# A change to a kernel

A Trainium2 kernel in raw Bass. Each change is traced through the code before it is run; then its result is given, and at the end why.

## The inputs

From the reference program:

~~~python
D_MODEL = 1024
BATCH = 1
SEQ = 512
DEPTH = 1
DEC_BATCH = 8
DEC_SEQ = 4
PAST_LEN = 4096
PAGE_SIZE = 128
N_META = 16
D_CONV = D_MODEL // 2
CONV_W = 31
N_HEADS = 8
HEAD_DIM = 64
D_ATTN = N_HEADS * HEAD_DIM
IDX_HEADS = 8
IDX_DIM = 64
TOP_K_MAX = 256
N_BUCKETS = 32
MAX_EXACT = N_BUCKETS // 2
REL_MAX_DIST = 128
D_FF = 2816
FFN_CONV_W = 3
Q_BLOCK = 64
EPS = 1e-6
ATTN_SCALE = HEAD_DIM ** -0.5
IDX_SCALE = (IDX_HEADS * IDX_DIM) ** -0.5
N_IN = 2 * D_CONV + 3 * D_ATTN + IDX_HEADS * IDX_DIM + IDX_DIM + IDX_HEADS + 2 * D_MODEL
kernel_name = 'hybrid_conformer_dsa_convffn_step'
_drawn_inputs = setup_inputs
def setup_inputs(seed: int = 0) -> dict:
    key = jax.random.key(seed)
    ks = jax.random.split(key, 32)
    n_pages = PAST_LEN // PAGE_SIZE
    n_used = DEC_BATCH * n_pages
    n_pool = n_used + n_used // 4
    def nrm(k, shape, s):
        return jax.random.normal(k, shape, jnp.float32) * s
    return {
        'x_prompt': nrm(ks[0], (BATCH, SEQ, D_MODEL), 1.0),
        'x_sample': nrm(ks[1], (DEC_BATCH, DEC_SEQ, D_MODEL), 1.0),
        'cache_k': nrm(ks[2], (DEPTH, n_pool, PAGE_SIZE, N_HEADS, HEAD_DIM), 1.0),
        'cache_v': nrm(ks[3], (DEPTH, n_pool, PAGE_SIZE, N_HEADS, HEAD_DIM), 1.0),
        'cache_idx_k': nrm(ks[4], (DEPTH, n_pool, PAGE_SIZE, IDX_DIM), 1.0),
        'page_table': jax.random.permutation(ks[5], n_pool)[:n_used].reshape(DEC_BATCH, n_pages).astype(jnp.int32),
        'state_conv': nrm(ks[6], (DEPTH, DEC_BATCH, CONV_W - 1, D_CONV), 0.5),
        'state_ffn_conv': nrm(ks[7], (DEPTH, DEC_BATCH, FFN_CONV_W - 1, D_FF), 1.0),
        'meta_tokens': nrm(ks[8], (N_META, D_MODEL), 1.0),
        'g_attn_norm': 1.0 + nrm(ks[9], (DEPTH, D_MODEL), 0.02),
        'w_in': nrm(ks[10], (DEPTH, D_MODEL, N_IN), D_MODEL ** -0.5),
        'conv_w': nrm(ks[11], (DEPTH, CONV_W, D_CONV), CONV_W ** -0.5),
        'conv_b': nrm(ks[12], (DEPTH, D_CONV), 0.02),
        'conv_ln_g': 1.0 + nrm(ks[13], (DEPTH, D_CONV), 0.02),
        'conv_ln_b': nrm(ks[14], (DEPTH, D_CONV), 0.02),
        'w_a_out': nrm(ks[15], (DEPTH, D_CONV, D_MODEL), D_CONV ** -0.5),
        'q_norm_g': 1.0 + nrm(ks[16], (DEPTH, HEAD_DIM), 0.02),
        'k_norm_g': 1.0 + nrm(ks[17], (DEPTH, HEAD_DIM), 0.02),
        'rel_bias': nrm(ks[18], (N_BUCKETS, N_HEADS), 0.5),
        'w_b_out': nrm(ks[19], (DEPTH, D_ATTN, D_MODEL), D_ATTN ** -0.5),
        'w_o': nrm(ks[20], (DEPTH, D_MODEL, D_MODEL), D_MODEL ** -0.5),
        'g_ffn_norm': 1.0 + nrm(ks[21], (DEPTH, D_MODEL), 0.02),
        'w_up': nrm(ks[22], (DEPTH, D_MODEL, 2 * D_FF), D_MODEL ** -0.5),
        'ffn_conv_w': nrm(ks[23], (DEPTH, FFN_CONV_W, D_FF), FFN_CONV_W ** -0.5),
        'ffn_conv_b': nrm(ks[24], (DEPTH, D_FF), 0.02),
        'w_down': nrm(ks[25], (DEPTH, D_FF, D_MODEL), D_FF ** -0.5),
    }
def setup_inputs(seed=0):
    import zlib
    import numpy as np
    out = dict(_drawn_inputs(seed))
    spreads = {}
    factors = {'conv_b': 4.132,
     'conv_ln_g': 6.946,
     'conv_ln_b': 8.0,
     'q_norm_g': 8.0,
     'k_norm_g': 8.15,
     'g_ffn_norm': 2.707,
     'ffn_conv_b': 5.733,
     'rel_bias': 3.137}
    for name, (base, spread) in spreads.items():
        noise = np.random.default_rng([zlib.crc32(name.encode()), seed]).standard_normal(out[name].shape)
        drawn = base * np.exp(spread * noise) if base else spread * noise
        out[name] = __import__('jax').numpy.asarray(drawn.astype(out[name].dtype))
    for name, factor in factors.items():
        out[name] = (out[name] * factor).astype(out[name].dtype)
    return out
~~~

## The kernel

This version passes the check below. Parts that the changes do not touch are left out, as marked.

~~~python
from contextlib import ExitStack
import numpy as np
import concourse.bass as bass
from concourse import mybir
# ... lines 5 to 10 stand in the diff
ACT = mybir.ActivationFunctionType
AX = mybir.AxisListType
D_MODEL, SEQ, DEC_BATCH, DEC_SEQ = 1024, 512, 8, 4
PAST_LEN, PAGE_SIZE, N_META = 4096, 128, 16
D_CONV, CONV_W, N_HEADS, HEAD_DIM = 512, 31, 8, 64
IDX_DIM, TOP_K, N_BUCKETS, REL_MAX_DIST = 64, 256, 32, 128
D_FF, FFN_CONV_W, EPS = 2816, 3, 1e-6
ATTN_SCALE = HEAD_DIM ** -0.5
IDX_SCALE = (N_HEADS * IDX_DIM) ** -0.5
NS = DEC_BATCH * DEC_SEQ
NPR = SEQ + N_META
T = NS + NPR
HALF = T // 2
P = 128
NT = -(-T // P)
ROWS = [min(P, T - P * r) for r in range(NT)]
KM = D_MODEL // P
KC = D_CONV // P
# ... lines 29 to 31 left out
BIG = 1e30
NPAGE = PAST_LEN // PAGE_SIZE
SUB = P // NPAGE
JT = PAST_LEN // P
SEGS = 4
REACH = 480
TOEP = REACH + P
# ... lines 39 to 48 left out
def _pack_layout():
    at = 0
# ... lines 51 to 62 left out
def shape_constants():
# ... lines 64 to 83 left out
    row, key = np.arange(NS)[:, None], np.arange(NS)[None, :]
# ... lines 85 to 99 left out
    toep = np.zeros((N_BUCKETS + 1, TOEP + P - 1), np.float32)
# ... lines 101 to 107 left out
    return pack, toep, new
class InOrder:
    def __init__(self, engine, own):
        self.engine, self.own, self.count = engine, own, {}
    def __call__(self, instruction, sem=None, free=False):
# ... lines 113 to 126 left out
def build_in(nc, IN, OUT, ctx):
    def sem(name):
        return ctx.enter_context(nc.semaphore(name))
    def scratch(name, shape, dt=F32):
        return nc.dram_tensor(name, shape, dt, kind="Internal").ap()
    top = [16512]
    def region(nbytes):
        at = top[0]
        top[0] += -(-nbytes // 32) * 32
        assert top[0] <= 229368, top[0]
        return at
    class Place:
# ... lines 139 to 145 stand in the diff
            return t
    fixed = Place(region(16128), 16128)
    XN = region(KM * T * 4)
    WR = region(2 * 16384)
    LONG = region(17920 + 10240 + 11232 + 33600)
    QKT, VN, IDX, ATT = LONG, LONG + 17920, LONG + 28160, LONG + 39392
    M1 = region(KM * T * 4)
    SGB = region(KM * T * 4)
    SEL = region(4 * T * 4)
# ... lines 155 to 157 left out
    g64 = fixed("g64", [P, 2, HEAD_DIM])
# ... lines 159 to 173 left out
    ident, ones = C("ident"), C("ones")
    conv_col = cols[:, 0:KC * 34].rearrange("p (c k) -> p c k", k=34)
# ... lines 176 to 181 left out
    qT, kT = q("qT", [P, KC, T]), q("kT", [P, KC, T])
    vnat = Place(VN, 10240)("vnat", [P, NT, 512])
# ... lines 184 to 188 left out
    q = Place(ATT, 33600)
    xnat = q("xnat", [P, NT, D_MODEL])
    xjunk = q("xjunk", [P, D_MODEL])
    q = Place(M1, 2 * KM * T * 4)
    rows_conv, rows_ffn, rows_norm = q("rows_conv", [34, D_CONV]), q("rows_ffn", [4, D_FF]), q("rows_norm", [2, D_MODEL])
    toep_hot, toep_row = q("toep_hot", [N_BUCKETS + 1, TOEP + P - 1]), q("toep_row", [N_HEADS, TOEP + P - 1])
    q = Place(ATT, 33600)
    kraw = q("kraw", [P, JT * IDX_DIM])
    kselT = [q(f"kselT{i}", [P, JT // 2, P]) for i in range(2)]
    prod = q("prod", [P, JT, NS])
    qis = q("qis", [P, DEC_BATCH, 2, NS])
    wB = q("wB", [P, DEC_BATCH, N_HEADS * DEC_SEQ])
    q = Place(ATT, 33600)
    gluT = q("gluT", [P, KC, GLU_T])
    hT = q("hT", [P, KC, T])
# ... lines 204 to 206 left out
    q = Place(ATT, 33600)
    toep = q("toep", [P, N_HEADS, TOEP])
    pr = [q(f"pr{i}", [P, T]) for i in range(2)]
    pT = q("pT", [P, NT, P])
    hotk = [q("hotk0", [N_BUCKETS, DEC_SEQ, TOP_K + NS])]
    psnew = q("psnew", [NS, P])
    q = Place(M1, KM * T * 4)
    m1 = q("m1", [P, KM, T])
    sgb = Place(SGB, KM * T * 4)("sgb", [P, KM, T])
    x2T = Place(SGB, KM * T * 4)("x2T", [P, KM, T])
    q = Place(M1, 2 * KM * T * 4)
    q = Place(SGB, KM * T * 4)
# ... lines 219 to 224 stand in the diff
    tapped = [nc.alloc_sbuf_tensor_at(f"tapped{i}", [P, T], F32, offset=at) for i, at in enumerate((SA + 8448 + CONV_W * P * 4, IDX + (NT - 1) * T * 4))]
    HOT = P // 2
    q = Place(IDX, 11232)
    hot_a, hot_b = [q("hot_a0", [P, HOT, 16], F16)], [q("hot_b0", [P, HOT, 48], F16)]
    q = Place(SA, 26700)
    hot_a.append(q("hot_a1", [P, HOT, 16], F16))
    hot_b.append(q("hot_b1", [P, HOT, 48], F16))
    q = Place(SA, 26700)
    segS = q("segS", [P, 1024 + NS])
    junk = q("junk", [P, 1024 + NS])
    qdup = nc.alloc_sbuf_tensor_at("qdup", [NS, N_HEADS, 2, IDX_DIM], F32, offset=q.at)
# ... lines 236 to 239 left out
    q = Place(SA, 26700)
# ... lines 241 to 243 left out
    q = Place(XN, KM * T * 4)
# ... lines 245 to 250 left out
    q = Place(WR + 16384, 16384)
    tokB = [q(f"tokB{i}", [N_BUCKETS, 4 * TOP_K]) for i in range(2)]
    hotk.append(q("hotk1", [N_BUCKETS, DEC_SEQ, TOP_K + NS]))
    hi_at, lo_at = Place(XN, KM * T * 4), Place(M1, KM * T * 4)
    xnH, xnL = hi_at("xnH", [P, KM, T], F32R), lo_at("xnL", [P, KM, T], F32R)
    wraw, wlo, whi = [], [], []
    for i in range(3):
        at = LONG + 16384 * i
# ... lines 259 to 261 left out
    q = Place(SEL, 4 * T * 4 + 26700)
    atail = q("atail", [P, NF, 18])
    fst = q("fst", [P, NF, 16])
    ychunk = [nc.alloc_sbuf_tensor_at(f"ychunk{i}", [P, NT, P], F32, offset=q.at + NT * P * 4 * i) for i in range(2)]
# ... lines 266 to 270 left out
    spots += [q.at + tile * i for i in range((q.end - q.at) // tile)]
# ... lines 272 to 284 left out
    oT = qT
    def st(a, n=1):
        return stat[:, a:a + n]
    ws = stat[:, 0:NT * 8].rearrange("p (r h) -> p r h", h=8)
    ssq, rms = st(40, 8), st(48, 8)
    rm2, rm3 = st(56, 8), st(64, 8)
    offj = st(72, JT)
    thr_need = st(104, 2 * NS)
# ... lines 293 to 299 stand in the diff
    G = [nc.alloc_psum_tensor(f"G{i}", [P, 2, 512], F32) for i in range(2)]
    TB = nc.alloc_psum_tensor("TB", [P, 2, 512], F32)
    UB = nc.alloc_psum_tensor("UB", [P, 2, 512], F32)
    w_in = IN["w_in"][0].rearrange("(k p) n -> p k n", p=P)
    w_up = IN["w_up"][0].rearrange("(k p) n -> p k n", p=P)
    w_dn = IN["w_down"][0].rearrange("(k p) n -> p k n", p=P)
# ... lines 306 to 311 left out
    blocks.append(("ya", KC, D_MODEL, [(0, D_MODEL, IN["w_a_out"][0].rearrange("(k p) n -> p k n", p=P))]))
    blocks.append(("yb", KC, D_MODEL, [(0, D_MODEL, IN["w_b_out"][0].rearrange("(k p) n -> p k n", p=P))]))
# ... lines 314 to 321 left out
    def fview(buf, i):
        k, n, _ = fblocks[i]
# ... lines 324 to 328 left out
    products += [(k, c) for c in range(KC) for k in ("a", "g")]
    products += [("ga", n) for n in range(4, KM)] + [("cv", c) for c in range(2)] + [(k, n) for k in ("gb", "ya") for n in range(KM)]
    products += [("at", a) for a in range(NT * N_HEADS)]
# ... lines 332 to 341 left out
    for key in products:
        if key[0] not in ("at", "cv", "ua", "ub", "dn"):
# ... lines 344 to 349 left out
    g_ready, g_freed = sem("g_ready"), [sem("g_freed0"), sem("g_freed1")]
    s_pack, s_rows, s_misc = sem("s_pack"), sem("s_rows"), sem("s_misc")
    s_x = [sem(f"s_x{r}") for r in range(NT)]
    s_out = sem("s_out")
    s_y = [sem("s_y0"), sem("s_y1")]
    names = """cols_ready cols_done toep_ready toep_done toep_scr toep_loaded x_sq x_scaled x_trans xn_done qk_nat
# ... lines 356 to 364 stand in the diff
        hot_page dve_tap pool_tap pool_product diag_w_ready diag_used qis_clear""".split()
    S = {n: sem(n) for n in names}
    k_stored = [sem("k_stored0"), sem("k_stored1")]
    s_kraw = sem("s_kraw")
    s_tok = [sem("s_tok0"), sem("s_tok1")]
    s_qb = [sem(f"s_qb{i}") for i in range(4)]
# ... lines 371 to 375 left out
    scr_toep = scratch("scr_toep", [N_HEADS, TOEP + P - 1])
# ... lines 377 to 387 left out
    def tiles(r):
        return P * r, ROWS[r]
    def att_tile(r):
        t0, n = tiles(r)
        first = max(t0, NS)
        return first, t0 + n - first, t0 + n - NS, REACH - (first - NS)
# ... lines 394 to 403 left out
    def freed(eng, key):
        eng.wait_ge(g_freed[turn[key] % 2], turn[key] // 2 + 1)
    def bank(key):
        return G[turn[key] % 2], (g_freed[turn[key] % 2], turn[key] // 2 + 1)
# ... lines 408 to 413 left out
    COMPARE = 32
# ... lines 415 to 431 left out
    def out_rows(eng, prompt, decode, src, done, which):
        for r in which:
# ... lines 434 to 437 left out
            else:
                a = P * r - NS
                eng.dma_start(prompt[a:a + ROWS[r]], x[0:ROWS[r]]).then_inc(done, 16)
# ... lines 441 to 453 left out
    def _(sp):
        sp.dma_start(pack[:, :], IN["c_pack"]).then_inc(s_pack, 16)
        for dst, src in ((rows_norm[0:1, :], IN["g_attn_norm"]), (rows_norm[1:2, :], IN["g_ffn_norm"]),
# ... lines 457 to 460 left out
            sp.dma_start(dst, src).then_inc(s_rows, 16)
        for i in range(SUB):
            sp.dma_start(page_i[i::SUB, :], IN["page_table"].rearrange("b n -> n b"), allow_slow_non_contiguous=True).then_inc(s_misc, 16)
        for i, name in enumerate(("q_norm_g", "k_norm_g")):
            sp.dma_start(g64[:, i, :], bass.AP(IN[name].tensor, 0, [[0, P], [1, HEAD_DIM]])).then_inc(s_misc, 16)
        def lists(b):
            sp.wait_ge(S["list_ready"], 2 * (b + 1))
            sp.dma_start(scr_row[b].rearrange("(q a c) -> a q c", q=4, a=16), row_list[:, :, :]).then_inc(S["list_stored"], 16)
            sp.dma_start(scr_tok[b].rearrange("(q a c) -> a q c", q=4, a=16), tok_list[:, :, :]).then_inc(S["list_stored"], 16)
            sp.wait_ge(S["list_stored"], 32 * (b + 1))
            sp.dma_start(gather_row[:, b, :], scr_row[b].rearrange("(x p) -> p x", p=P), allow_slow_non_contiguous=True).then_inc(S["list_loaded"], 16)
        for i, (name, k, n, parts) in enumerate(blocks):
# ... lines 473 to 475 left out
            if name == "yb":
                conv_done(sp)
                sp.wait_ge(S["prompt_mask"], NT - 1)
                sp.wait_ge(S["nat_trans"], 3 * NT)
                for buf in range(2):
                    sp.wait_ge(k_stored[buf], 16 * (4 - 2 * buf))
                sp.wait_ge(s_out, 16 * 2 * (NT + 1))
                sp.wait_ge(S["q_stored"], 16)
                for t in range(NS):
                    if t >= 4:
                        sp.wait_ge(S["qk_done"], t - 3)
                    sp.dma_start(qB[:, t % 4, :], bass.AP(scr_q.tensor, t * 512, [[0, P], [1, 512]])).then_inc(s_qb[t % 4], 16)
# ... lines 488 to 494 stand in the diff
                ready(sp, ("yb", 0))
                sp.dma_start(fstn[:, :], IN["state_ffn_conv"][0].rearrange("b e c -> (b e) c")).then_inc(S["fst_loaded"], 16)
            if i >= 2:
                sp.wait_ge(g_ready, last_use[blocks[i - 2][0]] + 1)
            for a, b, src in parts:
                sp.dma_start(ring(i, k, n)[:, :, a:b], src).then_inc(w_loaded[i % 2], 16)
        ready(sp, ("yb", KM - 1))
        for i, (k, n, parts) in enumerate(fblocks):
            if 3 <= i < NF + 3:
                ready(sp, ("ub", i - 3))
            elif i >= NF + 3 and (i - 3 - NF) % 2:
                ready(sp, ("dn", (i - 3 - NF) // 2))
            elif i >= NF + 3:
                sp.wait_ge(S["dn_half"], (i - 3 - NF) // 2 + 1)
            for a, b, src in parts:
                sp.dma_start(fview(wraw, i)[:, :, a:b], src).then_inc(f_loaded[i % 3], 16)
    @block.tensor
    def _(pe):
        def begin(key):
# ... lines 514 to 516 left out
            if key[0] not in ("at", "cv", "ua", "ub", "dn"):
                at = block_at[block_of(key)]
                pe.wait_ge(w_loaded[at % 2], loads_at[at])
# ... lines 520 to 522 left out
        def natural(key, n):
            r = key[1]
            t0, rows = tiles(r)
# ... lines 526 to 594 left out
        for r in range(NT):
# ... lines 596 to 598 left out
            pe.transpose(TB[:, 1, 0:rows], kinat[0:rows, r, 0:2 * IDX_DIM], ident[0:rows, 0:rows]).then_inc(S["t1_ready"], 1)
# ... lines 600 to 633 left out
        for h in range(N_HEADS):
            lo = 64 * (h % 2)
# ... lines 636 to 646 left out
        for i in range(4 * N_HEADS):
            r, h = 1 + i // N_HEADS, i % N_HEADS
            t0, rows, seen, _ = att_tile(r)
            if i >= 2:
                pe.wait_ge(S["pi_relu"], i - 1)
            buf, lo = (TB, UB)[i % 2], 64 * (h % 2)
# ... lines 653 to 704 left out
        for i in range(2 * KC):
            if i >= 1:
                pe.wait_ge(S["st_done"], i)
            pe.transpose(TB[:, 0, 0:120], stn[:, i // KC, (i % KC) * P:(i % KC + 1) * P], ident[0:120, 0:120]).then_inc(S["st_ready"], 1)
        taps_done = [0]
        def conv_taps(count):
            for _ in range(count):
# ... lines 712 to 715 left out
                half, at = divmod(k, TAPS_A)
# ... lines 717 to 730 left out
        pe.wait_ge(S["st_done"], 2 * KC)
# ... lines 732 to 743 left out
        pe.wait_ge(S["st_done"], 2 * KC)
        freed(pe, ("a", KC - 1))
        for i, (a, b, _) in enumerate(CONV_ROWS):
            if i >= 1:
                pe.wait_ge(S["cvo_done"], i)
            for c in range(KC):
                last = pe.transpose(TB[0:b - a, 0, c * P:(c + 1) * P], gluT[:, c, a:b], ident)
            last.then_inc(S["cvo_ready"], 1)
        for n in range(4):
            transposed(("gb", n), KM, 512, (n % 4) * P, xnT)
        for stage in range(2):
            if stage == 0:
                conv_done(pe)
            else:
                pe.wait_ge(S["ln_sq"], KC)
            for i, (a, b) in enumerate(halves()):
                for c in range(KC):
                    src = hT[:, c, a:b] if stage == 0 else gluT[:, c, a:b]
                    last = pe.matmul(UB[:, i, 0:b - a], ones, src, start=(c == 0), stop=(c == KC - 1))
            last.then_inc(S["ln_mm"], 1)
            for n in range(4 + 2 * stage, 6 + 2 * stage):
                transposed(("gb", n), KM, 512, (n % 4) * P, xnT)
        pe.wait_ge(S["silu_done"], KC)
        for n in range(KM):
            transposed(("ya", n), KC, D_MODEL, n * P, hT)
        def logits(a):
# ... lines 770 to 790 stand in the diff
                                    ident[0:rows, 0:rows])
            last.then_inc(S["at_trans"], 1)
        def weighted_sum(a):
# ... lines 794 to 813 stand in the diff
            if bb == 0 and g:
                pe.wait_ge(S["pv_masked"], g)
            for qq in range(DEC_SEQ):
                i = DEC_SEQ * bb + qq
                last = pe.matmul(UB[:, 1, 0:TOP_K + NS], relpad[:, 120 - 8 * i:248 - 8 * i], hotk[b % 2][:, qq, :],
                                 start=(i == 0), stop=(i == 15))
            last.then_inc(S["hotk_used"], 1)
        def group_logits(g):
            rows = slice(g * P, (g + 1) * P)
            pe.wait_ge(S["qk_done"], 16 * (g + 1))
            if g:
                pe.wait_ge(S["ov_done"], g)
            for c in range(2):
                pe.transpose(TB[:, 1, c * P:(c + 1) * P], lgat[:, g, c, :], ident)
            pe.transpose(TB[:, 1, 256:288], lnew[:, rows], ident[0:NS, 0:NS])
            pe.matmul(TB[:, 1, 300:301], C("spread", NS)[:, rows], nold[0:NS], start=True, stop=True)
            pe.matmul(TB[:, 1, 304:336], C("spread", NS)[:, rows], newneg[:, :], start=True, stop=True).then_inc(S["grp_lt"], 1)
        def group_probs(g):
            pe.wait_ge(S["grp_prob"], g + 1)
            for c in range(2):
                pe.transpose(TB[:, 1, c * P:(c + 1) * P], lts[:, c * P:(c + 1) * P], ident)
            pe.transpose(TB[0:NS, 1, 256:384], lts[:, 256:288], ident).then_inc(S["grp_pt"], 1)
        def values_sum(i):
            g, il = i // 16, i % 16
            if il == 0:
                pe.wait_ge(S["grp_ptd"], g + 1)
                pe.matmul(UB[:, 1, :], psnew[:, :], vnat[0:NS, 0, :], start=True, stop=False, skip_group_check=True).then_inc(S["new_used"], 1)
            buf, arrived, count = value_buffer(i)
            pe.wait_ge(arrived, count)
            at = 32 * (il // 4)
            for c in range(2):
                last = pe.matmul(UB[at:at + 32, 1, :], psT[:, c, il, :], buf[:, c, :], start=False, stop=(il == 15 and c == 1), skip_group_check=True)
            last.then_inc(S["pv_used"], 1)
        def group_out(g):
            pe.wait_ge(S["pv_masked"], g + 1)
            for c in range(KC):
                last = pe.matmul(TB[:, 1, c * 16:(c + 1) * 16], ovm[:, c * P:(c + 1) * P], C("token_of"), start=True, stop=True)
            last.then_inc(S["ov_ready"], 1)
        pe.wait_ge(S["newhot_loaded"], 32)
        pe.wait_ge(S["relpad_done"], 2)
        logits(0)
        logits(1)
        for a in range(NT * N_HEADS):
            turn_probs(a)
# ... lines 858 to 863 stand in the diff
                group_logits(AT_LOGITS[a])
            if a in AT_PROBS:
                group_probs(AT_PROBS[a])
            if a in AT_VALUES:
# ... lines 868 to 879 stand in the diff
        pe.wait_ge(S["xres_loaded"], 16 * X_PIECES)
        def square_sum(n):
            pe.wait_ge(S["x2_sq"], n + 1)
            for i, (a, b) in enumerate(halves()):
                last = pe.matmul(UB[:, i, 0:b - a], ones, sq560[:, a:b], start=(n == 0), stop=(n == KM - 1))
            last.then_inc(S["x2_mm"], 1)
        for n in range(KM):
            out, w = begin(("wo", n)), weights(("wo", n), KM, 512)
            for i, (a, b) in enumerate(halves()):
                for k in range(KM):
                    last = pe.matmul(out[:, i, 0:b - a], w[:, k, (n % 4) * P:(n % 4 + 1) * P], m1[:, k, a:b], start=(k == 0), stop=(k == KM - 1))
                    for r in range(NT if k == 0 else 0):
                        t0, rows = tiles(r)
                        c, d = max(t0, a), min(t0 + rows, b)
                        if c < d:
                            pe.matmul(out[:, i, c - a:d - a], xres[0:rows, r, n * P:(n + 1) * P], ident[0:rows, c - t0:d - t0],
# ... lines 896 to 901 left out
        for f in range(NF):
            last = pe.transpose(TB[:, f // 11, (f % 11) * 16:(f % 11 + 1) * 16], fstn[:, f * P:(f + 1) * P], ident[0:16, 0:16])
# ... lines 904 to 927 left out
        def out_trans(n):
# ... lines 929 to 931 left out
            for r in range(NT):
                t0, rows = tiles(r)
# ... lines 934 to 954 left out
    def _(dve):
        step = InOrder(dve, S["dv_own"])
# ... lines 957 to 966 left out
        def xn_out(r):
            t0, rows = tiles(r)
# ... lines 969 to 1018 left out
        for i in range(4 * N_HEADS):
            r, h = 1 + i // N_HEADS, i % N_HEADS
            _, rows, seen, u0 = att_tile(r)
# ... lines 1022 to 1026 left out
        def search_step():
# ... lines 1028 to 1039 left out
            for r in range(1, NT):
                _, rows, seen, _ = att_tile(r)
                at = r - 1 if i == COMPARE else r + 3
# ... lines 1043 to 1061 left out
        for s, key in enumerate(SLOTS):
            kind, r = key
            if kind in "qk":
                t0, rows = tiles(r)
# ... lines 1066 to 1069 left out
                step(dve.tensor_reduce(ssq[0:rows, 0:8], natsq[0:rows, :].rearrange("p (h d) -> p h d", d=64), AX.X, ALU.add), S["kin_done"])
                step(dve.tensor_scalar(v, ssq[0:rows, 0:8], 1.0 / HEAD_DIM, EPS, ALU.mult, ALU.add))
# ... lines 1072 to 1078 left out
                step(dve.tensor_tensor(dst, src[0:rows, 0, :].rearrange("p (h d) -> p h d", d=64), y.unsqueeze(2).to_broadcast([rows, 8, 64]), ALU.mult), free)
                gain = g64[0:rows, "qk".index(kind), :].unsqueeze(1).to_broadcast([rows, 8, 64])
                step(dve.tensor_tensor(dst, dst, gain, ALU.mult), S["qk_nat"])
            if kind == "g":
                src, free = bank(("a", r))
                freed(dve, key)
                a3 = src[:, :, 0:HALF]
                decode = gluT[:, r, GLU:].rearrange("p (b e) -> p b e", b=DEC_BATCH)[:, :, EXT:]
                if r == 0:
                    for c in range(KC):
# ... lines 1089 to 1093 left out
            for _ in range(bis_after[key]):
                search_step()
        for r in range(1, NT):
            _, rows, seen, _ = att_tile(r)
            sc, thr = sel[0:rows, r - 1, NS:NS + seen], bitsP[0:rows, r - 1:r].bitcast(F32)
            at_thr, rank = junk[0:rows, 0:seen], compared[0:rows, r - 1, 0:seen]
            step(dve.tensor_scalar(at_thr, sc, thr, None, ALU.is_equal))
# ... lines 1101 to 1107 stand in the diff
        step(dve.tensor_copy(thr_need[0:NS, 2:4], TB[0:NS, 1, 32:34]))
        step(dve.tensor_copy(natS[0:NS, :], thr_need[0:NS, 2:4]))
        thr32, need32 = natS[0:NS, 0:1], natS[0:NS, 1:2]
        step(dve.tensor_scalar(diag[:, 0:NS], ident[0:NS, 0:NS], thr32, None, ALU.mult))
        step(dve.tensor_scalar(diag[:, NS:], ident[0:NS, 0:NS], need32, None, ALU.mult), S["diag_ready"])
        new_in, at32, cum32, m32 = newsc[:, :], newm[:, 0:NS], newm[:, NS:2 * NS], newm[:, 2 * NS:]
# ... lines 1114 to 1117 left out
        def spread_j(x):
            return x.unsqueeze(2).to_broadcast([P, NS, JT])
        def v3(x):
            return x[:, :].rearrange("p (t j) -> p t j", j=JT)
        def prefix(src, dst, which):
            step(dve.tensor_tensor_scan(dst[:, :], src[:, :], src[:, :], 0.0, ALU.add, ALU.max))
            step(dve.tensor_tensor(scan_base, v3(dst)[:, :, 0], v3(src)[:, :, 0], ALU.subtract))
            step(dve.tensor_tensor(scan_tot, v3(dst)[:, :, JT - 1], scan_base, ALU.subtract), S["rank_ready"])
            dve.wait_ge(S["rank_mm"], which)
            step(dve.tensor_tensor(scan_base, TB[:, 1, 128:128 + NS], scan_base, ALU.subtract))
# ... lines 1128 to 1131 left out
        step(dve.tensor_copy(eqtot[0:NS], TB[0:NS, 1, 192:193]))
# ... lines 1133 to 1135 left out
        step(dve.tensor_scalar(cum32, cum32, eqtot[0:NS], need32, ALU.add, ALU.is_le))
# ... lines 1137 to 1147 left out
        for x in range(2 * DEC_BATCH):
# ... lines 1149 to 1152 left out
            one, other = hot_a[i], hot_b[i]
            step(dve.tensor_tensor(one[:, :, :], tai[:, part].unsqueeze(2).to_broadcast([P, HOT, 16]), iota, ALU.is_equal), free=True)
            step(dve.tensor_tensor(other[:, :, 0:16], tci[:, part].unsqueeze(2).to_broadcast([P, HOT, 16]), iota, ALU.is_equal))
            for qq in range(2):
                keys = slice(qq * JT, (qq + 1) * JT)
                step(dve.tensor_tensor(other[:, keys, 32:48], other[:, keys, 0:16], offj.unsqueeze(2).to_broadcast([P, JT, 16]), ALU.mult),
# ... lines 1159 to 1162 left out
        dve.wait_ge(S["st_done"], 2 * KC)
# ... lines 1164 to 1177 left out
        dve.wait_ge(S["ln_mm"], 1)
        for c in range(KC):
            step(dve.scalar_tensor_tensor(halved(hT[:, c, :]), UB[:, :, 0:HALF], -1.0 / D_CONV, halved(hT[:, c, :]), ALU.mult, ALU.add), S["ln_ready"])
        dve.wait_ge(S["ln_mm"], 2)
        step(dve.tensor_scalar(halved(lnt[:, 0, :]), UB[:, :, 0:HALF], 1.0 / D_CONV, EPS, ALU.mult, ALU.add))
        rsqrt(lnt[:, 1, :], lnt[:, 0, :], lnt[:, 2, :])
# ... lines 1184 to 1203 stand in the diff
            dve.wait_ge(s_qb[i % 4], 16 * (i // 4 + 1))
            x = ksel[i % 4]
            step(dve.tensor_tensor(x[:, :, :], x[:, :, :], qB[:, qq, :].unsqueeze(1).to_broadcast([P, 2, 512]), ALU.mult))
            col = (i % 16) * 8
            for c in range(2):
                last = dve.tensor_reduce(lgat[:, g, c, col:col + 8], x[:, c, :].rearrange("p (h d) -> p h d", d=64), AX.X, ALU.add)
# ... lines 1210 to 1212 left out
        for n in range(KM):
            src, free = bank(("ya", n))
            ready(dve, ("ya", n))
            freed(dve, ("ga", n))
# ... lines 1217 to 1219 left out
        def hot_buckets(b):
            dve.wait_ge(s_tok[b % 2], 16 * (b // 2 + 1))
            if b >= 2:
                dve.wait_ge(S["hotk_used"], b - 1)
# ... lines 1224 to 1228 left out
            step(dve.scalar_tensor_tensor(hot, away, C("bucket_lo", N_BUCKETS), hot, ALU.is_ge, ALU.mult), S["hotk_ready"])
        def group_max(g):
            dve.wait_ge(S["grp_scaled"], g + 1)
            step(dve.tensor_copy(nolds, TB[:, 1, 300:301]))
            step(dve.tensor_scalar(negs[:, 0:TOP_K], C("pos"), nolds, -BIG, ALU.is_ge, ALU.mult), free=True)
            step(dve.tensor_copy(negs[:, TOP_K:], TB[:, 1, 304:336]), free=True)
            step(dve.tensor_tensor(lts[:, :], UB[:, 1, 0:288], lts[:, :], ALU.add))
            step(dve.tensor_tensor(lts[:, :], lts[:, :], negs[:, :], ALU.add))
            step(dve.tensor_reduce(gmx, lts[:, :], AX.X, ALU.max, negate=True), S["grp_max"])
        def group_prob(g):
            dve.wait_ge(S["grp_exp"], g + 1)
            step(dve.reciprocal(gsum, gsum))
            step(dve.tensor_scalar(lts[:, :], lts[:, :], gsum, None, ALU.mult), S["grp_prob"])
        def group_out(g):
            dve.wait_ge(S["pv_used"], 16 * (g + 1))
            own = C("head_of").unsqueeze(2).to_broadcast([P, N_HEADS, HEAD_DIM])
            step(dve.tensor_tensor(ovm[:, :].rearrange("p (h d) -> p h d", d=HEAD_DIM), UB[:, 1, :].rearrange("p (h d) -> p h d", d=HEAD_DIM), own, ALU.mult), S["pv_masked"])
            dve.wait_ge(S["ov_ready"], g + 1)
            step(dve.tensor_copy(oT[:, :, 16 * g:16 * g + 16], TB[:, 1, 0:64].rearrange("p (c i) -> p c i", i=16)), S["ov_done"])
        ready(dve, ("gb", KM - 1))
        step(dve.memset(psT[:, :, :, :], 0.0), S["psT_clear"])
# ... lines 1250 to 1260 stand in the diff
                hot_buckets(AT_HOT[a])
            if a in AT_LOGITS:
                group_max(AT_LOGITS[a])
            if a in AT_PROBS:
# ... lines 1265 to 1270 stand in the diff
            step(dve.tensor_tensor(fview(wlo, i), fview(wraw, i), fview(whi, i).bitcast(F32), ALU.subtract), S["f_split"])
        for n in range(KM):
            src, free = bank(("yb", n))
            ready(dve, ("yb", n))
            freed(dve, ("gb", n))
            step(dve.tensor_tensor(halved(sgb[:, n, :]), src[:, :, 0:HALF], halved(sgb[:, n, :]), ALU.mult), free)
            step(dve.tensor_tensor(m1[:, n, :], m1[:, n, :], sgb[:, n, :], ALU.add), S["yb_done"])
        for i in range(3):
            low_weights(i)
        dve.wait_ge(S["x2_mm"], KM)
        step(dve.tensor_scalar(halved(rstd560[:, :]), UB[:, :, 0:HALF], 1.0 / D_MODEL, EPS, ALU.mult, ALU.add))
        rsqrt(rt560[:, :], rstd560[:, :], sq560[:, :])
        for n in range(KM + 1):
# ... lines 1284 to 1287 left out
            if n >= 1:
                dve.wait_ge(S["xn2_high"], n)
                step(dve.tensor_tensor(xnL[:, n - 1, :], acv[(n - 1) % 2][:, :], xnH[:, n - 1, :].bitcast(F32), ALU.subtract), S["xn2_done"], free=True)
# ... lines 1291 to 1293 left out
        def ffn_conv(f):
# ... lines 1295 to 1298 left out
            if f >= 2:
                freed(dve, ("ub", f - 2))
# ... lines 1301 to 1333 left out
    def _(act):
        step = InOrder(act, S["act_own"])
# ... lines 1336 to 1346 left out
        def take_nat(i, dst, r):
            t0, rows = tiles(r)
# ... lines 1349 to 1380 left out
        for r in range(NT):
            t0, rows = tiles(r)
# ... lines 1383 to 1408 left out
        for i in range(4 * N_HEADS):
            r = 1 + i // N_HEADS
            _, rows, seen, _ = att_tile(r)
# ... lines 1412 to 1414 left out
            flat = (TB, UB)[i % 2][0:rows, :, :].rearrange("p a b -> p (a b)")[:, 0:seen]
# ... lines 1416 to 1436 left out
        for i in range(2 * KC):
            half, c = i // KC, i % KC
            act.wait_ge(S["st_ready"], i + 1)
# ... lines 1440 to 1445 left out
        for x in range(2 * DEC_BATCH):
# ... lines 1447 to 1450 left out
            act.activation(other[:, :, 16:32], other[:, :, 0:16], ACT.Copy, scale=C("page_of")).then_inc(S["hot_page"], 1)
# ... lines 1452 to 1455 left out
        for i, (a, b, batches) in enumerate(CONV_ROWS):
            act.wait_ge(S["cvo_ready"], i + 1)
            if i >= 1:
                act.wait_ge(S["cvo_stored"], 16 * stored)
            step(act.activation(cvo[0:b - a, :], TB[0:b - a, 0, :], ACT.Copy), S["cvo_done"])
            if not batches:
                act.dma_start(OUT["p_conv"][0, 0], cvo[0:EXT, :]).then_inc(S["cvo_stored"], 16)
                stored += 1
            for m, batch in enumerate(batches):
                p0 = m * (EXT + DEC_SEQ) + DEC_SEQ
                act.dma_start(OUT["s_conv"][0, batch], cvo[p0:p0 + EXT, :]).then_inc(S["cvo_stored"], 16)
# ... lines 1467 to 1471 left out
        act.wait_ge(S["cvo_ready"], len(CONV_ROWS))
        for c in range(KC):
            act.wait_ge(S["ln_ready"], c + 1)
            step(act.activation(gluT[:, c, 0:T], hT[:, c, :], ACT.Square), S["ln_sq"], free=True)
        for n in range(4, KM):
            gate("gb", n)
        for c in range(KC):
            act.wait_ge(S["ln_ready"], KC + c + 1)
            step(act.activation(hT[:, c, :], hT[:, c, :], ACT.Silu, bias=conv_col[:, c, 33:34], scale=conv_col[:, c, 32:33]), S["silu_done"], free=True)
        act.wait_ge(S["cvo_stored"], 16 * (1 + DEC_BATCH))
        ready(act, ("ya", KM - 1))
        act.wait_ge(S["toep_scr"], 16)
        act.dma_start(toep[:, :, :], bass.AP(scr_toep.tensor, 0, [[1, P], [TOEP + P - 1, N_HEADS], [1, TOEP]])).then_inc(S["toep_loaded"], 16)
        act.wait_ge(S["new_lg"], 1)
        for a in range(2):
            last = act.activation(lnew[:, :].rearrange("p (t h) -> p h t", h=N_HEADS)[:, a::2],
# ... lines 1488 to 1502 stand in the diff
            act.wait_ge(S["grp_max"], g + 1)
            step(act.activation(lts[:, :], lts[:, :], ACT.Exp, bias=gmx, accum_out=gsum), S["grp_exp"], free=True)
        def group_turn(g):
            act.wait_ge(S["grp_pt"], g + 1)
            act.wait_ge(S["psT_clear"], 1)
            x = TB[:, 1, 0:256].rearrange("p (c i h) -> p c i h", c=2, h=N_HEADS)
            for m in range(4):
                act.activation(psT[:, :, m::4, 8 * m:8 * m + 8], x[:, :, m::4, :], ACT.Copy)
            step(act.activation(psnew[:, :], TB[0:NS, 1, 256:384], ACT.Copy), S["grp_ptd"], free=True)
        act.wait_ge(S["pr_clear"], 2)
# ... lines 1513 to 1522 stand in the diff
            if a >= 1:
                act.wait_ge(S["at_pv"], a)
            full, width = min(r + 1, 4), P if rows > 64 else rows
            last = act.activation(pT[:, 0:full, 0:rows], UB[:, 0, 0:4 * width].rearrange("p (c t) -> p c t", t=width)[:, 0:full, 0:rows], ACT.Copy)
# ... lines 1527 to 1539 stand in the diff
        for n in range(KM):
            src, free = bank(("wo", n))
            ready(act, ("wo", n))
            step(act.activation(x2T[:, n, :].rearrange("p (i t) -> p i t", i=2), src[:, :, 0:HALF], ACT.Copy), free)
            if n >= 1:
                act.wait_ge(S["x2_mm"], n)
            step(act.activation(sq560[:, :], x2T[:, n, :], ACT.Square), S["x2_sq"], free=True)
# ... lines 1547 to 1549 left out
        step(act.activation(fst[:, :, :].rearrange("p (a f) e -> p a f e", a=2),
                            TB[:, :, 0:11 * 16].rearrange("p a (f e) -> p a f e", e=16), ACT.Copy), S["fst_done"])
        def up_in(f):
            src, free = bank(("ua", f))
# ... lines 1554 to 1558 left out
            act.activation(ext[:, :, 0:FEXT], fst[:, f, :].rearrange("p (b e) -> p b e", e=FEXT), ACT.Copy)
            act.activation(ext[:, :, FEXT:], src[:, 0, 0:NS].rearrange("p (b e) -> p b e", b=DEC_BATCH), ACT.Copy)
            act.activation(x[:, FEXT:FEXT + HALF - NS], src[:, 0, NS:HALF], ACT.Copy)
            step(act.activation(x[:, FEXT + HALF - NS:AEXT], src[:, 1, 0:HALF], ACT.Copy), free)
            step(act.activation(atail[:, f, 0:FEXT], x[:, AEXT - FEXT:AEXT], ACT.Copy), S["ua_in"], free=True)
            step(act.activation(atail[:, f, FEXT:].rearrange("p (b e) -> p b e", e=FEXT), ext[:, :, DEC_SEQ:], ACT.Copy), S["ua_in"], free=True)
        def high_hidden(f):
            freed(act, ("ub", f))
            step(act.activation(hfH[f][:, :], hf[f][:, :], ACT.Copy), S["hf_high"], free=True)
# ... lines 1568 to 1598 left out
    def _(pool):
# ... lines 1600 to 1642 left out
        pool.wait_ge(S["prompt_mask"], NT - 1)
        pool.wait_ge(S["st_done"], 2 * KC)
# ... lines 1645 to 1647 left out
        def tap_product(k):
            a, b = conv_views(POOL_CHUNK, k)
            to, to_dec = (out, dec) if k == 0 else conv_out(tapped[k % 2])
            bias = w[:, 31:32] if k == 0 else 0.0
# ... lines 1652 to 1654 left out
            pool.tensor_scalar(to, a, w[:, k:k + 1], bias, ALU.mult, ALU.add).then_inc(S["pool_product"], 1)
# ... lines 1656 to 1679 left out
        def values(i):
            if 20 <= i < 24:
                pool.wait_ge(S["qk_done"], NS)
            elif i >= 4:
                pool.wait_ge(S["pv_used"], i - 3 if i < 20 else i - 7)
            gather(v_rows, value_buffer(i)[0], value_buffer(i)[1], i)
        def tokens(b):
            if b >= 2:
                pool.wait_ge(S["hotk_ready"], b - 1)
            pool.dma_start(tokB[b % 2][:, :], bass.AP(scr_tok.tensor, 4 * TOP_K * b, [[0, N_BUCKETS], [1, 4 * TOP_K]])).then_inc(s_tok[b % 2], 16)
        pool.wait_ge(S["prompt_mask"], NT - 1)
# ... lines 1691 to 1703 left out
        pool.wait_ge(S["cvo_stored"], 16 * (1 + DEC_BATCH))
# ... lines 1705 to 1732 left out
        for n in range(KM):
# ... lines 1734 to 1738 left out
            pool.dma_start(OUT["y_prompt"][0, head + 3 * P:, c], y[0:ROWS[4], 4, :]).then_inc(done, 16)
# ... lines 1740 to 1742 left out
        pool.wait_ge(S["cvo_stored"], 16 * (1 + DEC_BATCH))
# ... lines 1744 to 1764 left out
    for name, shape in _OUTS:
# ... lines 1766 to 1769 left out
~~~

## The check

Each version is built for the chip and then run in the instruction-level simulator with its race detector on. The run must end, and the outputs must be finite and agree with the reference within bounds. A version can fail by a data race, a semaphore race, a deadlock, NaN or inf, wrong values, a read of memory that it has not written, or a refusal by the build. The simulator fills memory that was never written with NaN and refuses most reads of bytes that still belong to an earlier tile.

## Change 1, to the kernel above

~~~diff
--- before.py
+++ after.py
@@ -5,6 +5,7 @@
 F32 = mybir.dt.float32
 F32R = mybir.dt.float32r
 F16 = mybir.dt.float16
+BF16 = mybir.dt.bfloat16
 I32 = mybir.dt.int32
 U32 = mybir.dt.uint32
 ALU = mybir.AluOpType
@@ -139,7 +140,7 @@
         def __init__(self, at, size):
             self.at, self.end = at, at + size
         def __call__(self, name, shape, dt=F32):
-            n = int(np.prod(shape[1:])) * (2 if dt == F16 else 4)
+            n = int(np.prod(shape[1:])) * (2 if dt in (F16, BF16) else 4)
             t = nc.alloc_sbuf_tensor_at(name, shape, dt, offset=self.at)
             self.at += -(-n // 32) * 32
             assert self.at <= self.end, (name, self.at, self.end)
@@ -219,6 +220,10 @@
     scoreT = q("scoreT", [P, NS, JT])
     ta, tb, tc = q("ta", [P, NS * JT]), q("tb", [P, NS * JT]), q("tc", [P, NS * JT])
     sel = Place(SEL, 4 * T * 4)("sel", [P, 4, T])
+    q = Place(SEL, 4 * T * 4)
+    selb = q("selb", [P, 4, T], BF16)
+    identb = q("identb", [P, P], BF16)
+    onat = q("onat", [P, 512])
     compared = Place(IDX, 11232)("compared", [P, NT - 1, T])
     TAPS_A = 16
     diag_w = [nc.alloc_sbuf_tensor_at(f"diag_w{i}", [P, TAPS_A - i, P], F32, offset=SA + 8448 + TAPS_A * P * 4 * i) for i in range(2)]
@@ -293,7 +298,8 @@
     scan_base, scan_tot = st(168, NS), st(200, NS)
     cntS, needS, nold = st(232), st(233), st(234)
     cntP, posP, needP = st(236, 4), st(240, 4), st(244, 4)
-    mxs, sums, rinv, posS, eqtot = st(248, 2), st(250, 2), st(252, 2), st(254), st(255)
+    mxs, posS, eqtot = st(248, 2), st(254), st(255)
+    sums, rinv = st(264, 16), st(280, 8)
     gmx, gsum, nolds = st(256), st(257), st(258)
     natS = st(260, 2)
     diag = spare[0:NS, 0:2 * NS]
@@ -356,9 +362,9 @@
         qk_sq nat_trans nat_done t1_ready t1_done w_diag q_stored ki_trans ki_done sc_ready sc_done newsc_ready
         seg_ready seg_done newcol_done pi_ready pi_relu pi_acc cnt_ready bis_ready diag_ready bcast_ready
         rank_ready rank_mm hot_ready cmp_ready cmp_free list_ready list_stored list_loaded qk_done stn_loaded
-        st_ready st_done cvo_ready cvo_done cvo_stored ln_sq ln_mm ln_ready silu_done at_max at_prob at_trans
-        at_pT at_pv at_o new_lg new_done hotk_ready hotk_used grp_lt grp_scaled grp_max grp_exp grp_prob grp_pt
-        grp_ptd pv_used new_used pv_masked ov_ready ov_done at_rinv psT_clear pr_clear yb_done x2_sq x2_mm
+        st_ready st_done cvo_ready cvo_done cvo_stored ln_sq ln_mm ln_ready silu_done at_trans
+        at_pT at_pv at_o o_turned oT_done new_lg new_done hotk_ready hotk_used grp_lt grp_scaled grp_max grp_exp grp_prob grp_pt
+        grp_ptd pv_used new_used pv_masked ov_ready ov_done at_exp psT_clear pr_clear yb_done x2_sq x2_mm
         xn2_done fst_ready fst_done fst_loaded ua_in ua_conv ua_silu xres_loaded y_trans y_nat tail_trans
         tail_done dv_own act_own kin_done q_dup newsc_done newcol_ready pair_ready pick_ready pages_done
         relpad_done prompt_mask newhot_loaded f_high f_split xn2_val xn2_high hf_high hf_split dn_half hot_raw
@@ -488,7 +494,7 @@
             if name == "wo0":
                 sp.wait_ge(S["new_used"], 2)
             if name == "wo1":
-                sp.wait_ge(S["at_o"], NT * N_HEADS)
+                sp.wait_ge(S["at_o"], NT)
                 for r in range(NT):
                     for p0, m, src in x_rows(r):
                         sp.dma_start(xres[p0:p0 + m, r, :], src).then_inc(S["xres_loaded"], 16)
@@ -770,21 +776,21 @@
             r, h = a // N_HEADS, a % N_HEADS
             t0, rows, seen, _ = att_tile(r)
             out, lo = begin(("at", a)), 64 * (h % 2)
-            u0 = att_tile(r)[3]
             for c in range(0, seen, 512):
                 d = min(c + 512, seen)
                 x = out[0:rows, c // 512, 0:d - c]
-                pe.matmul(x, qT[lo:lo + 64, h // 2, t0:t0 + rows], kT[lo:lo + 64, h // 2, NS + c:NS + d], start=True, stop=False)
+                last = pe.matmul(x, qT[lo:lo + 64, h // 2, t0:t0 + rows], kT[lo:lo + 64, h // 2, NS + c:NS + d], start=True, stop=r == 0)
                 if r:
-                    pe.matmul(x, ident[:, 0:rows], sel[:, r - 1, NS + c:NS + d], start=False, stop=False)
-                last = pe.matmul(x, ident[:, 0:rows], toep[:, h, TOEP - u0 - d:TOEP - u0 - c][:, ::-1], start=False, stop=True)
+                    last = pe.matmul(x, identb[0:rows, 0:rows], selb[0:rows, r - 1, NS + c:NS + d], start=False, stop=True)
             last.then_inc(g_ready, 1)
         def turn_probs(a):
             r = a // N_HEADS
             _, rows, _, _ = att_tile(r)
-            pe.wait_ge(S["at_prob"], a + 1)
+            pe.wait_ge(S["at_exp"], a + 1)
             if a >= 1:
                 pe.wait_ge(S["at_pT"], a)
+            if a % N_HEADS == 1 and r:
+                pe.wait_ge(S["oT_done"], r)
             step = P if rows > 64 else rows
             for k in range(r + 1):
                 last = pe.transpose(UB[0:ROWS[k], 0, k * step:k * step + rows], pr[a % 2][0:rows, k * P:k * P + ROWS[k]],
@@ -794,20 +800,25 @@
             r, h = a // N_HEADS, a % N_HEADS
             _, rows, _, _ = att_tile(r)
             pe.wait_ge(S["at_pT"], a + 1)
-            if a >= 1:
-                pe.wait_ge(S["at_o"], a)
-            lo = 64 * (h % 2)
+            if h == 0 and r:
+                pe.wait_ge(S["at_o"], r)
             for k in range(r + 1):
-                last = pe.matmul(TB[lo:lo + 64, 0, 0:rows], vnat[0:ROWS[k], k, h * 64:(h + 1) * 64], pT[0:ROWS[k], k, 0:rows],
+                last = pe.matmul(TB[0:rows, 0, h * 64:(h + 1) * 64], pT[0:ROWS[k], k, 0:rows], vnat[0:ROWS[k], k, h * 64:(h + 1) * 64],
                                  start=(k == 0), stop=(k == r))
             last.then_inc(S["at_pv"], 1)
+        def turn_out(r):
+            _, rows, _, _ = att_tile(r)
+            pe.wait_ge(S["at_o"], r + 1)
+            for c in range(KC):
+                last = pe.transpose(UB[:, 0, c * P:c * P + rows], onat[0:rows, c * P:(c + 1) * P], ident[0:rows, 0:rows])
+            last.then_inc(S["o_turned"], 1)
         pe.wait_ge(S["cvo_done"], len(CONV_ROWS))
         for h in range(N_HEADS):
             lo = 64 * (h % 2)
             last = pe.matmul(TB[0:NS, h % 2, h // 2 * NS:(h // 2 + 1) * NS], kT[lo:lo + 64, h // 2, 0:NS], qT[lo:lo + 64, h // 2, 0:NS], start=True, stop=True)
         last.then_inc(S["new_lg"], 1)
         pe.wait_ge(S["new_done"], 1)
-        pe.wait_ge(S["toep_loaded"], 16)
+        pe.wait_ge(S["prompt_mask"], NT)
         def bias(b):
             g, bb = b // GROUP, b % GROUP
             pe.wait_ge(S["hotk_ready"], b + 1)
@@ -858,6 +869,8 @@
             if a + 2 < NT * N_HEADS:
                 logits(a + 2)
             weighted_sum(a)
+            if a % N_HEADS == 0 and a:
+                turn_out(a // N_HEADS - 1)
             if a in AT_BIAS:
                 bias(AT_BIAS[a])
             if a in AT_LOGITS:
@@ -868,12 +881,12 @@
                 values_sum(AT_VALUES[a])
             if a in AT_OUT:
                 group_out(AT_OUT[a])
-        pe.wait_ge(S["at_o"], NT * N_HEADS)
-        pe.wait_ge(S["at_pT"], NT * N_HEADS)
+        turn_out(NT - 1)
         for i in range(1 + max(AT_VALUES.values()), NS):
             values_sum(i)
         group_out(1)
         pe.wait_ge(S["ov_done"], 2)
+        pe.wait_ge(S["oT_done"], NT)
         for n in range(KM):
             transposed(("yb", n), KC, D_MODEL, n * P, oT)
         pe.wait_ge(S["yb_done"], KM)
@@ -1101,7 +1114,8 @@
             step(dve.tensor_tensor_scan(rank, at_thr, at_thr, 0.0, ALU.add, ALU.max))
             step(dve.scalar_tensor_tensor(rank, rank, needP[0:rows, r - 1:r], at_thr, ALU.is_le, ALU.mult))
             step(dve.scalar_tensor_tensor(rank, sc, thr, rank, ALU.is_gt, ALU.add))
-            step(dve.tensor_scalar(sc, rank, 1.0, BIG, ALU.subtract, ALU.mult), S["prompt_mask"])
+            step(dve.tensor_scalar(selb[0:rows, r - 1, NS:NS + seen], rank, 1.0, BIG, ALU.subtract, ALU.mult), S["prompt_mask"])
+        step(dve.tensor_copy(identb[:, :], ident), S["prompt_mask"])
         step(dve.tensor_copy(thr_need[:, 0:1], bitsS[:, 0:1].bitcast(F32)))
         step(dve.tensor_copy(thr_need[:, 1:2], needS), S["pair_ready"])
         dve.wait_ge(S["pick_ready"], 1)
@@ -1184,20 +1198,25 @@
         for c in range(KC):
             step(dve.tensor_tensor(hT[:, c, :], hT[:, c, :], lnt[:, 1, :], ALU.mult), S["ln_ready"])
         def at_max(a):
-            r = a // N_HEADS
-            _, rows, seen, _ = att_tile(r)
-            src, _ = bank(("at", a))
+            r, h = a // N_HEADS, a % N_HEADS
+            _, rows, seen, u0 = att_tile(r)
+            src, free = bank(("at", a))
             ready(dve, ("at", a))
+            if a >= 2:
+                dve.wait_ge(S["at_trans"], a - 1)
             flat = src[0:rows, :, :].rearrange("p a b -> p (a b)")[:, 0:seen]
-            largest = mxs[0:rows, a % 2:a % 2 + 1]
-            step(dve.tensor_reduce(largest, flat, AX.X, ALU.max, negate=True))
-            step(dve.tensor_scalar(largest, largest, ATTN_SCALE, None, ALU.mult), S["at_max"])
-        def at_prob(a):
-            r = a // N_HEADS
-            _, rows, seen, _ = att_tile(r)
-            freed(dve, ("at", a))
-            one = rinv[0:rows, a % 2:a % 2 + 1]
-            step(dve.reciprocal(one, sums[0:rows, a % 2:a % 2 + 1]), S["at_rinv"])
+            bias = toep[0:rows, h, TOEP - u0 - seen:TOEP - u0][:, ::-1]
+            step(dve.tensor_tensor_reduce(pr[a % 2][0:rows, NS:NS + seen], flat, bias, -ATTN_SCALE, BIG * BIG, ALU.add, ALU.min,
+                                          accum_out=mxs[0:rows, a % 2:a % 2 + 1]), free, free=True)
+        def at_out(r):
+            _, rows, _, _ = att_tile(r)
+            dve.wait_ge(S["at_pv"], N_HEADS * (r + 1))
+            if r:
+                dve.wait_ge(S["o_turned"], r)
+            which = N_HEADS * (r % 2)
+            step(dve.reciprocal(rinv[0:rows, :], sums[0:rows, which:which + N_HEADS]))
+            step(dve.tensor_tensor(onat[0:rows, :].rearrange("p (h d) -> p h d", d=HEAD_DIM), TB[0:rows, 0, :].rearrange("p (h d) -> p h d", d=HEAD_DIM),
+                                   rinv[0:rows, :].unsqueeze(2).to_broadcast([rows, N_HEADS, HEAD_DIM]), ALU.mult), S["at_o"], free=True)
         def key_product(i):
             g, qq = i // 16, i % 4
             dve.wait_ge(s_ksel[i % 4], 32 * (i // 4 + 1))
@@ -1250,11 +1269,13 @@
         ready(dve, ("ya", KM - 1))
         for i in range(2):
             step(dve.memset(pr[i][:, 0:NS], 0.0), S["pr_clear"])
+        dve.wait_ge(S["toep_loaded"], 16)
         at_max(0)
         for a in range(NT * N_HEADS):
-            at_prob(a)
             if a + 1 < NT * N_HEADS:
                 at_max(a + 1)
+            if a % N_HEADS == 0 and a:
+                at_out(a // N_HEADS - 1)
             if a + EARLY_KEYS < NS:
                 key_product(a + EARLY_KEYS)
             if a in AT_HOT:
@@ -1265,6 +1286,7 @@
                 group_prob(AT_PROBS[a])
             if a in AT_OUT:
                 group_out(AT_OUT[a])
+        at_out(NT - 1)
         group_out(1)
         def low_weights(i):
             dve.wait_ge(S["f_high"], i + 1)
@@ -1488,15 +1510,19 @@
                                   TB[0:NS, a, 0:4 * NS].rearrange("p (h t) -> p h t", t=NS), ACT.Copy)
         step(last, S["new_done"], free=True)
         def at_exp(a):
-            r = a // N_HEADS
+            r, h = a // N_HEADS, a % N_HEADS
             _, rows, seen, _ = att_tile(r)
-            act.wait_ge(S["at_max"], a + 1)
-            if a >= 2:
-                act.wait_ge(S["at_trans"], a - 1)
-            src, free = bank(("at", a))
-            flat = src[0:rows, :, :].rearrange("p a b -> p (a b)")[:, 0:seen]
-            step(act.activation(pr[a % 2][0:rows, NS:NS + seen], flat, ACT.Exp, bias=mxs[0:rows, a % 2:a % 2 + 1], scale=ATTN_SCALE,
-                                accum_out=sums[0:rows, a % 2:a % 2 + 1]), free, free=True)
+            freed(act, ("at", a))
+            if h == 0 and r >= 2:
+                act.wait_ge(S["at_o"], r - 1)
+            x, which = pr[a % 2][0:rows, NS:NS + seen], N_HEADS * (r % 2) + h
+            step(act.activation(x, x, ACT.Exp, bias=mxs[0:rows, a % 2:a % 2 + 1], scale=-1.0,
+                                accum_out=sums[0:rows, which:which + 1]), S["at_exp"], free=True)
+        def take_out(r):
+            t0, rows, _, _ = att_tile(r)
+            act.wait_ge(S["o_turned"], r + 1)
+            src = UB[:, 0, :].rearrange("p (c t) -> p c t", t=P)[:, :, 0:rows]
+            step(act.activation(oT[:, :, t0:t0 + rows], src, ACT.Copy), S["oT_done"], free=True)
         def group_scale(g):
             act.wait_ge(S["grp_lt"], g + 1)
             step(act.activation(lts[:, :], TB[:, 1, 0:288], ACT.Copy, scale=ATTN_SCALE), S["grp_scaled"], free=True)
@@ -1513,10 +1539,7 @@
         at_exp(0)
         for a in range(NT * N_HEADS):
             r, h = a // N_HEADS, a % N_HEADS
-            t0, rows, seen, _ = att_tile(r)
-            act.wait_ge(S["at_rinv"], a + 1)
-            x = pr[a % 2][0:rows, NS:NS + seen]
-            step(act.activation(x, x, ACT.Copy, scale=rinv[0:rows, a % 2:a % 2 + 1]), S["at_prob"], free=True)
+            _, rows, _, _ = att_tile(r)
             if a + 1 < NT * N_HEADS:
                 at_exp(a + 1)
             act.wait_ge(S["at_trans"], a + 1)
@@ -1527,13 +1550,13 @@
             if r == 4:
                 last = act.activation(pT[0:ROWS[4], 4, 0:rows], UB[0:ROWS[4], 0, 4 * width:4 * width + rows], ACT.Copy)
             step(last, S["at_pT"], free=True)
-            act.wait_ge(S["at_pv"], a + 1)
-            lo = 64 * (h % 2)
-            step(act.activation(oT[lo:lo + 64, h // 2, t0:t0 + rows], TB[lo:lo + 64, 0, 0:rows], ACT.Copy), S["at_o"], free=True)
+            if h == 0 and r:
+                take_out(r - 1)
             if a in AT_LOGITS:
                 group_scale(AT_LOGITS[a])
             if a in AT_PROBS:
                 group_turn(AT_PROBS[a])
+        take_out(NT - 1)
         def high_weights(i):
             act.wait_ge(f_loaded[i % 3], f_loads[i])
             step(act.activation(fview(whi, i), fview(wraw, i), ACT.Copy), S["f_high"], free=True)
~~~

### Trace

1. Hunks in order.
- `BF16` and its 2-byte size in `Place`.
- `selb`, `identb`, `onat` laid over `sel` in SEL.
- `sums` moves to stat 264..279 and `rinv` to 280..287.
- Semaphores: `at_max`, `at_prob`, `at_rinv` go; `at_exp`, `o_turned`, `oT_done` come.
- SP waits `at_o` for NT.
- PE logits lose the toep product, and the mask product becomes bf16 with K = rows.
- `turn_probs`, `weighted_sum` (now token-major in TB bank 0) and `turn_out` (UB bank 0) change. PE waits `prompt_mask` NT in place of `toep_loaded`.
- DVE writes `selb` and `identb`. `at_max` becomes one `tensor_tensor_reduce` into `pr`, and `at_out` is new.
- ACT `at_exp` works in place, and `take_out` is new.

2. Overlay of SEL. `selb` is 4*560*2 = 4480 B, `identb` 256 B at 4480, `onat` 2048 B at 4736, ending at 6784 of 8960. Could `selb` for r destroy a `sel` slice still needed? `sel` slice r-1 starts at 2240(r-1), `selb` at 1120(r-1). For r=1 the write lands on `sel` slice 0, but it reads only `rank`, after `sc` was used. r=2 covers slice 0, r=3 and r=4 cover slice 1, all finished. `identb` covers slice 2 after the loop. No live slice is hit.

3. Count of `prompt_mask`: the loop r=1..4 gives 4 and `identb` gives the fifth, so `wait_ge(..., NT)` = 5 is reachable and covers both operands. The waits for NT-1 elsewhere remain attainable.

4. Bias arithmetic. The old index at column n was TOEP-u0-1-n. The new slice `TOEP - u0 - seen:TOEP - u0` reversed gives the same. r=0: u0=480, seen=96, start 32. r=4: u0=0, seen=528, start 80. The stored value is -(logit+bias)*ATTN_SCALE, its minimum is -max, and `scale=-1.0` with that bias gives exp(x-max). `BIG * BIG` is above fp32 range. As the start of a minimum it acts as infinity and leaves the minimum unchanged. How the builder takes it is not printed.

5. `pr` and `mxs`. `at_max(a)` for a>=2 waits `at_trans` a-1, so PE has transposed a-2, which itself followed `at_exp`. ACT reads after `freed(act, ("at", a))`, incremented by the DVE instruction that writes `pr` and `mxs`. Columns 0:NS are cleared before ACT's `pr_clear` wait. The moved toep wait stands ahead of `at_max(0)` on DVE.

6. `sums` has halves 0..7 and 8..15. At r=2 ACT waits `at_o` 1 before rewriting tile 0's half; at r=4 it waits 3. `at_out` waits `at_pv` 8(r+1), after all eight exps. The reciprocal is not `free`, as the nolds/negs pair in `group_max` is written, so `rinv` is settled. The width of `stat` is not printed; 288 columns are required.

7. Turning. At a=8, PE issues `turn_probs(8)`, `logits(10)`, then `weighted_sum(8)`, which waits `at_o` 1. DVE at a=8 runs `at_max(9)` and then `at_out(0)`, needing `at_pv` 8 from a=7. No cycle arises. `turn_out(0)` follows, with UB bank 0 released by `at_pT` 9. ACT `take_out(0)` comes after `at_pT` 9, and `turn_probs(9)` waits `oT_done` 1. Last: `turn_out(4)`, `take_out(4)`, then `oT_done` 5 before yb. `onat` reuse waits `o_turned` r. `oT` is `qT`, but tile r columns are written after all logits of tile r.

8. The mask product. Old: `ident[:, 0:rows]` against `sel[:, ...]`, K=128, the whole array height. New: `identb[0:rows, 0:rows]` against `selb[0:rows, ...]`, so K=rows. Rows are 128 for r=1..3 and 560-512 = 48 for r=4. The product before it into the same `x` reads `qT[lo:lo + 64]`, with lo = 64 for odd h.

9. Do two row tiles now meet in one bank? Middle trip a=9 (r=1, h=1): K=64 at row 64, then K=128 spanning all rows, so they are not disjoint tiles. Trip a=33 (r=4, h=1): the first product sits on rows 64..127, the mask product on rows 0..47, both writing `out[0:48, 0, 0:512]`, then `out[0:48, 1, 0:16]`. The two occupy disjoint row groups. The Trainium skill (TensorE, Part 3) says such matmuls run concurrently, and its PSUM page says two TensorE writes from different row tiles of one tiling mode into one bank and quadrant raise a collision, with software left to order them.

10. Is there an order between them? Only the last mask product, that of `out[0:48, 1, 0:16]`, carries `then_inc(g_ready, 1)`, and no wait lies between the two. Program order of starts does not keep the writes apart. Even heads have lo=0, so both products sit in the low half and share a tile. Odd heads a=33, 35, 37, 39 are exposed. The kernel's own `new_lg` places odd heads in the other bank with `TB[0:NS, h % 2, ...]`, which separates the 0 and 64 row groups. The old K=128 mask product overlapped both halves, so this pairing is new.

11. Other places. `weighted_sum` uses K = 128 or 48 from row 0, the same low rows. The eight heads' groups in TB bank 0 run one after another, so a later start clears bits but no unfinished sum. `turn_out` starts at row 0. `xres` loading after `at_o` 5 follows every toep read on DVE and every pT read; its address is not printed.

12. Weighing. Semaphore counts, overlays and the DVE bias path close. What remains open is the unordered pair in tile 4's odd heads, reached at a=33 on every run, provided the checker models row-tile concurrency. Lesser doubts are the over-range start value and the width of `stat`. The forecast is a PSUM bank conflict, held with moderate confidence.

Verdict before the run: it fails with a data race (chance of passing: 45 in 100).

### Result

The version failed with a data race.

~~~text
PsumBankConflict: PSUM bank conflict (core 0): PE WRITE(G0) and the earlier PE WRITE(G0) both use PSUM bank 0, partitions 0-31, and nothing orders them: the earlier instruction is PE instruction #2710 and engine PE is only synchronized with PE instructions through #2693. PSUM collision: two Tensor Engine matmuls from different row tiles (stationary operands at SBUF partitions 64 and 0, tiling mode 64x64) write the same PSUM bank quadrant (partitions 0-47 and 0-47) without ordering. The PE array runs different row tiles of one tiling mode concurrently; on trn2 this is NRT error 1004 (PSUM_COLLISION) at 4 or more fp32 columns per matmul and silently wrong sums at 1-2 columns.
Prior Instruction I-3742 :  PE Matmult wait:S[g_freed0]>=46 out=[dt.float32@G0_set:[[1024, 48], [1, 512]]] in=[dt.float32@kT_72_set+143392:[[2240, 64], [1, 512]], dt.float32@qT_71_set+143872:[[2240, 64], [1, 48]]] start_tensor_calc=True stop_tensor_calc=False tile_size=(64, 64) tile_position=(64, 0) 
Current Instruction I-3743 :  PE Matmult out=[dt.float32@G0_set:[[1024, 48], [1, 512]]] in=[dt.bfloat16@selb_111_set+1712:[[2240, 48], [1, 512]], dt.bfloat16@identb_112_set:[[128, 48], [1, 48]]] start_tensor_calc=False stop_tensor_calc=True tile_size=(64, 64) tile_position=(0, 0) 
~~~

## Trying a fix

Steps 9 and 10 found it: I-3742 is the query-key product of an odd head (K=64, position (64, 0)), I-3743 the mask product with K=48 at (0, 0), both writing `out[0:48, 0, 0:512]`. The repair must give tile 4's mask product the full array height again, over rows 48 to 127 that hold zeros.

~~~diff
--- before.py
+++ after.py
@@ -782,5 +782,5 @@
                 last = pe.matmul(x, qT[lo:lo + 64, h // 2, t0:t0 + rows], kT[lo:lo + 64, h // 2, NS + c:NS + d], start=True, stop=r == 0)
                 if r:
-                    last = pe.matmul(x, identb[0:rows, 0:rows], selb[0:rows, r - 1, NS + c:NS + d], start=False, stop=True)
+                    last = pe.matmul(x, identb[:, 0:rows], selb[:, r - 1, NS + c:NS + d], start=False, stop=True)
             last.then_inc(g_ready, 1)
         def turn_probs(a):
@@ -1115,4 +1115,6 @@
             step(dve.scalar_tensor_tensor(rank, rank, needP[0:rows, r - 1:r], at_thr, ALU.is_le, ALU.mult))
             step(dve.scalar_tensor_tensor(rank, sc, thr, rank, ALU.is_gt, ALU.add))
+            if r == NT - 1:
+                step(dve.memset(selb[:, r - 1, NS:NS + seen], 0.0))
             step(dve.tensor_scalar(selb[0:rows, r - 1, NS:NS + seen], rank, 1.0, BIG, ALU.subtract, ALU.mult), S["prompt_mask"])
         step(dve.tensor_copy(identb[:, :], ident), S["prompt_mask"])
~~~

K=128 restores the row span of the passing kernel, so the pair no longer forms two 64-row tiles. The memset fills bytes 3424 to 4480 on all partitions, over `sel` slice 1, finished at r=2; slice 3 starts at 6720. It adds nothing to `prompt_mask`, and the fourth increment follows it. Zeros keep NaN out of the sum. Left are faults hidden behind a=33: `tensor_tensor_reduce` values, the late `turn_out` and `xres` overlays. Passing is likelier than not. Chance of passing: 77 in 100.

The patched version passed the check.

The run confirms that the pair was the fault and that zeros under full height serve; the patched version was not run on a chip. The patch cures the fault and keeps the whole change but the 48-row height. "must give" is too strong: a wait for the first product before the mask product would also order them. The memset and the full height were tested only together, so neither is proven alone. The check found no other fault in the patched version.

## Why change 1 failed

The deciding rule is in the message and in the Trainium skill's PSUM page: different row tiles of one tiling mode may not write one bank and quadrant unordered. A chip would be harmed too.

In the first kernel `ident[:, 0:rows]` contracted over all 128 partitions, so that product was no 64-row tile of the same mode.

The trace in hindsight. Steps 8 to 10 decided it and hold. The patched version keeps `BIG * BIG` and the 288 `stat` columns, so for the build and the simulator both lesser doubts of step 12 are settled. Its proviso, whether the checker models concurrent row tiles, is settled by the message. Step 6 on the unmarked reciprocal leans on `InOrder`, whose body is left out. Step 11 leaves the address of `xres` open; the patched version passed with its loading unchanged.

To carry over. When a change narrows the contraction height of a matmul that accumulates with others into one PSUM bank, work out each product's row tile for the short last tile and for odd heads. If full height is restored, check that the extra operand rows are written.
